# Hybrid attention and gated recurrence block with a convolutional feed-forward network

A Trainium2 kernel in Tile, and a series of changes to it. Each change is traced through the code, then its result is given.

The kernel streams its large weights as a list of `Part` objects: `run_stream` loads them on the sync queue into three raw slots, splits each into an F32R rounding `hi` and its remainder `lo`, and issues the TensorEngine matmuls of one k tile after another. Three products of rounded parts (four in `mm_cmp`) stand in for each full-precision product with these weights, and in every group but the last a `post` function empties the PSUM tile, or queues a task that does, when the group's k tiles end. Attention, recurrence and the input normalisation are generators in lanes; a lane traces its next step when the counter `now`, which grows by 655 for each 256-column tile, has reached its due time. The framework orders conflicting reads and writes by the order in which they were traced and hands a slot on when the last access of its tile is done. The last weight group keeps back half of its matmuls for row block 1, so that row block 0 is finished and stored while they run.

## The inputs

The reference program's inputs, by name, type and shape:

~~~text
x: float32 [1, 256, 2048]
g_mix: float32 [1, 2048]
w_in: float32 [1, 2048, 4632]
lru_conv_w: float32 [1, 4, 1024]
lru_conv_b: float32 [1, 1024]
lru_wa: float32 [1, 8, 128, 128]
lru_ba: float32 [1, 1024]
lru_wx: float32 [1, 8, 128, 128]
lru_bx: float32 [1, 1024]
lru_lambda: float32 [1, 1024]
cmp_pe_k: float32 [1, 32, 128]
cmp_w1_k: float32 [1, 4096, 128]
cmp_b1_k: float32 [1, 128]
cmp_w2_k: float32 [1, 128, 128]
cmp_pe_v: float32 [1, 32, 128]
cmp_w1_v: float32 [1, 4096, 128]
cmp_b1_v: float32 [1, 128]
cmp_w2_v: float32 [1, 128, 128]
g_lru_out: float32 [1, 1024]
g_attn_out: float32 [1, 1024]
w_out: float32 [1, 2048, 2048]
g_ffn: float32 [1, 2048]
w_up: float32 [1, 2048, 12288]
ffn_conv_w: float32 [1, 3, 6144]
ffn_conv_b: float32 [1, 6144]
w_down: float32 [1, 6144, 2048]
g_final: float32 [2048]
~~~

## The kernel

This version passes the check below.

~~~python
from collections import deque
from contextlib import ExitStack
import concourse.bass as bass
import concourse.tile as tile
from concourse import mybir
from concourse._compat import with_exitstack
from concourse.masks import make_causal_mask, make_identity
F32 = mybir.dt.float32
F32R = mybir.dt.float32r
AF = mybir.ActivationFunctionType
OP = mybir.AluOpType
AX = mybir.AxisListType
P = 128
S = 256
NB = S // P
D = 2048
KT = D // P
LRU = 1024
HEADS = 8
KVH = 2
GQA = HEADS // KVH
FF = 3 * D
NC = 15
CB = 32
CS = 16
EPS = 1e-6
NEG = -1e30
QSCALE = 128 ** -0.5
LOAD = 2048
PART = 1024
LOOK_LOAD = 5
LOOK_SPLIT = 2
FF_CUT = 3
TILE_NS = 655
TAIL = 8
C_X, C_G, C_Q, C_KC, C_VC, C_KS, C_VS, C_KW, C_VW, C_BG = (
    0, 1024, 2048, 3072, 3328, 3584, 3840, 4096, 4352, 4608)
class Part:
    def __init__(self, load, k0, nk, cols, mm, post):
        self.load, self.k0, self.nk, self.cols = load, k0, nk, cols
        self.mm, self.post, self.pre = mm, post, None
        self.hi = self.lo = None
class Lane:
    def __init__(self):
        self.tasks, self.due = deque(), 0
    def add(self, task):
        self.tasks.append(task)
    def run(self, now):
        while self.tasks and self.due <= now:
            try:
                self.due = max(self.due, now - TILE_NS) + next(self.tasks[0])
            except StopIteration:
                self.tasks.popleft()
    def drain(self):
        for t in self.tasks:
            for _ in t:
                pass
        self.tasks.clear()
@with_exitstack
def hymba_block(ctx, tc, x, g_mix, w_in, lru_conv_w, lru_conv_b, lru_wa, lru_ba, lru_wx, lru_bx, lru_lambda,
                cmp_pe_k, cmp_w1_k, cmp_b1_k, cmp_w2_k, cmp_pe_v, cmp_w1_v, cmp_b1_v, cmp_w2_v,
                g_lru_out, g_attn_out, w_out, g_ffn, w_up, ffn_conv_w, ffn_conv_b, w_down, g_final, out):
    nc = tc.nc
    PSUM = bass.MemoryType.PSUM
    pool = lambda name, bufs=1, **kw: ctx.enter_context(tc.tile_pool(name=name, bufs=bufs, **kw))
    cst = pool("cst")
    resp = pool("res")
    acts = pool("acts", 2 * KT // 4)
    rawp = pool("raw", 3)
    hip = pool("hi", 4)
    lop = pool("lo", 4)
    sm = pool("sm", 2)
    ev = pool("ev", 1)
    ps_mm = pool("ps_mm", 2, space=PSUM)
    ps_s = pool("ps_s", 2, space=PSUM)
    ps_t = pool("ps_t", 2, space=PSUM)
    mm = nc.tensor.matmul
    tt = nc.vector.tensor_tensor
    stt = nc.vector.scalar_tensor_tensor
    ts = nc.vector.tensor_scalar
    act = nc.scalar.activation
    ident = cst.tile([P, P], F32, name="ident")
    make_identity(nc, ident)
    xr = resp.tile([P, NB, D], F32, name="xr")
    x3 = x[0].rearrange("(b p) c -> p b c", p=P)
    def load_x(cg):
        nc.sync.dma_start(xr[:, :, cg * 512:(cg + 1) * 512], x3[:, :, cg * 512:(cg + 1) * 512])
    gm_row = cst.tile([KT, P], F32, name="gm_row")
    load_x(0)
    nc.scalar.dma_start(gm_row, g_mix[0].rearrange("(k p) -> k p", p=P))
    warm = rawp.tile([P, LOAD], F32, name="raw")[:, :256]
    nc.vector.memset(warm, 0.0)
    wps = ps_s.tile([P, 512], F32, name="s")
    for _ in range(6):
        mm(wps[:, :256], lhsT=warm[:, :P], rhs=warm, start=True, stop=True)
    mixctx, cmpctx = ExitStack(), ExitStack()
    mix = mixctx.enter_context(tc.tile_pool(name="mix", bufs=1))
    cmpp = cmpctx.enter_context(tc.tile_pool(name="cmpp", bufs=1))
    rows = cmpp.tile([98, P], F32, name="rows")
    frow = cmpp.tile([96, 2, P], F32, name="frow")
    perow = cmpp.tile([64, P], F32, name="perow")
    r128 = lambda v: v.rearrange("(k p) -> k p", p=P)
    def load_vectors():
        q = nc.gpsimd
        q.dma_start(perow[0:32], cmp_pe_k[0])
        q.dma_start(perow[32:64], cmp_pe_v[0])
        q.dma_start(rows[80:81], cmp_b1_k)
        q.dma_start(rows[81:82], cmp_b1_v)
        q.dma_start(rows[0:32], lru_conv_w[0].rearrange("t (k p) -> (t k) p", p=P))
        for r, v in ((32, lru_conv_b), (40, lru_ba), (48, lru_bx), (56, lru_lambda), (64, g_lru_out), (72, g_attn_out)):
            q.dma_start(rows[r:r + 8], r128(v[0]))
        q.dma_start(rows[82:98], r128(g_ffn[0]))
        q.dma_start(frow[:, 0], ffn_conv_w[0, 0:2].rearrange("t (k p) -> (t k) p", p=P))
        q.dma_start(frow[0:48, 1], r128(ffn_conv_w[0, 2]))
        q.dma_start(frow[48:96, 1], r128(ffn_conv_b[0]))
    load_vectors()
    ones = cst.tile([P, 1], F32, name="ones")
    nc.vector.memset(ones, 1.0)
    cmask = cst.tile([P, P], F32, name="cmask")
    make_causal_mask(nc, cmask, mask_val=NEG)
    cval = cst.tile([P, NB, NC], F32, name="cval")
    cneg = cst.tile([P, NB, NC], F32, name="cneg")
    nc.vector.memset(cval, 1.0)
    for b in range(NB):
        nc.gpsimd.affine_select(cval[:, b], cval[:, b], compare_op=OP.is_ge, fill=0.0, base=b * P - (CB - 1),
                                pattern=[[-CS, NC]], channel_multiplier=1)
    ts(cneg, cval, -1.0, -NEG, op0=OP.add, op1=OP.mult)
    gm = cst.tile([P, KT], F32, name="gm")
    vec = cst.tile([P, 98], F32, name="vec")
    fvec = cst.tile([P, 2, 96], F32, name="fvec")
    pe = cst.tile([P, 64], F32, name="pe")
    cols = lambda dst, src, n: (lambda t: (nc.tensor.transpose(t[:, :n], src, ident[:n, :n]),
                                           nc.vector.tensor_copy(dst, t[:, :n])))(ps_t.tile([P, 512], F32, name="pt"))
    cols(gm, gm_row, KT)
    conv_w = lambda tap, t: vec[:, tap * 8 + t:tap * 8 + t + 1]
    conv_b = lambda t: vec[:, 32 + t:33 + t]
    g_lru = lambda t: vec[:, 64 + t:65 + t]
    g_att = lambda t: vec[:, 72 + t:73 + t]
    g_ff = lambda t: vec[:, 82 + t:83 + t]
    f_w = lambda tap, t: fvec[:, tap // 2, (tap % 2) * 48 + t:(tap % 2) * 48 + t + 1]
    f_b = lambda t: fvec[:, 1, 48 + t:49 + t]
    def inv_sqrt(v, y):
        w = v.shape[-1]
        r = sm.tile([P, w], F32, name="rms_r")
        t = sm.tile([P, w], F32, name="rms_t")
        nc.vector.reciprocal(r, v)
        act(r, r, AF.Sqrt)
        if w == 1:
            stt(t, r, v, r, op0=OP.mult, op1=OP.mult)
        else:
            tt(t, r, r, op=OP.mult)
            tt(t, t, v, op=OP.mult)
        ts(t, t, -0.5, 1.5, op0=OP.mult, op1=OP.add)
        tt(y, r, t, op=OP.mult)
    def inv_rms(total, n, name):
        v = sm.tile(total.shape, F32, name="rms_v")
        y = cst.tile(total.shape, F32, name=name)
        ts(v, total, 1.0 / n, EPS, op0=OP.mult, op1=OP.add)
        inv_sqrt(v, y)
        return y
    def across(rs, name):
        t = ps_t.tile([P, 512], F32, name="pt")
        for b in range(NB):
            mm(t[:, b * P:(b + 1) * P], lhsT=rs[:, b:b + 1].to_broadcast([P, P]), rhs=ident, start=True, stop=True)
        r = cst.tile([P, S], F32, name=name)
        nc.vector.tensor_copy(r, t[:, :S])
        return r
    def over_pair(r):
        return r.unsqueeze(1).to_broadcast([P, 2, S])
    def split_new():
        return acts.tile([P, 4, 2, S], F32R, name="act")
    def scratch_new():
        return split_new().bitcast(F32)
    def two_parts(dst, src, gain=None):
        hi, lo = dst[:, 0], dst[:, 1]
        if gain is None:
            act(hi, src, AF.Copy)
            tt(lo, src, hi.bitcast(F32), op=OP.subtract)
        else:
            act(hi, src, AF.Copy, scale=gain)
            stt(lo, src, gain, hi.bitcast(F32), op0=OP.mult, op1=OP.subtract)
    def transpose_in(cg, g, dst):
        for pair in range(2):
            t = ps_t.tile([P, 512], F32, name="pt")
            for j in range(2):
                c = cg * 512 + (pair * 2 + j) * P
                for b in range(NB):
                    nc.tensor.transpose(t[:, j * S + b * P:j * S + (b + 1) * P], xr[:, b, c:c + P], ident)
            for j in range(2):
                i = pair * 2 + j
                two_parts(dst[:, i], t[:, j * S:(j + 1) * S], g(cg * 4 + i))
    junk = cst.tile([P, 512], mybir.dt.bfloat16, name="junk")
    def squares(dst, cg):
        for b in range(NB):
            act(junk, xr[:, b, cg * 512:(cg + 1) * 512], AF.Square, accum_out=dst[:, b, cg:cg + 1])
    parts = []
    lanes = {n: Lane() for n in ("x", "att", "lru", "gate")}
    def group(w, c0, ncols, kts, mm_fn, post, cuts=None, row0=0):
        part_k = PART // ncols
        load_k = LOAD // ncols // part_k * part_k
        cuts = cuts or [min(load_k, kts - k) for k in range(0, kts, load_k)]
        state, mine = {}, []
        for i, n in enumerate(cuts):
            k = sum(cuts[:i])
            src = w[row0 + k * P:row0 + (k + n) * P, c0:c0 + ncols].rearrange("(k p) c -> p k c", p=P)
            ld = {"src": src, "n": n, "cols": ncols, "k0": k, "tile": None, "room": None}
            for j in range(0, n, part_k):
                m = min(part_k, n - j)
                mine.append(Part(ld, k + j, m, ncols, (mm_fn, state, kts), post if k + j + m == kts else None))
        parts.extend(mine)
        return mine
    def emit_load(ld):
        size = ld["n"] * ld["cols"]
        room, at = ld["room"] or ({}, 0)
        t = room["t"] if at else rawp.tile([P, LOAD], F32, name="raw")
        room["t"] = t
        ld["tile"] = t[:, at:at + size].rearrange("p (k c) -> p k c", k=ld["n"])
        nc.sync.dma_start(ld["tile"], ld["src"])
    def emit_split(p):
        if p.pre:
            p.pre()
        i = p.k0 - p.load["k0"]
        src = p.load["tile"][:, i:i + p.nk].rearrange("p k c -> p (k c)")
        hi = hip.tile([P, PART], F32R, name="hi")
        lo = lop.tile([P, PART], F32R, name="lo")
        n = p.nk * p.cols
        act(hi[:, :n], src, AF.Copy)
        tt(lo[:, :n], src, hi[:, :n].bitcast(F32), op=OP.subtract)
        p.hi = hi[:, :n].rearrange("p (k c) -> p k c", k=p.nk)
        p.lo = lo[:, :n].rearrange("p (k c) -> p k c", k=p.nk)
    def run_stream():
        il = isp = 0
        now = 0
        for i, p in enumerate(parts):
            while il < len(parts) and il <= i + LOOK_LOAD:
                if parts[il].load["tile"] is None:
                    emit_load(parts[il].load)
                if il in on_load:
                    on_load[il]()
                il += 1
            while isp < len(parts) and isp <= i + (1 if i < 9 else LOOK_SPLIT if i < len(parts) - 9 else 3):
                emit_split(parts[isp])
                isp += 1
            fn, state, kts = p.mm
            for j in range(p.nk):
                fn(p, j, p.k0 + j, state, kts)
                now += TILE_NS * p.cols // 256
                if p.post and j == p.nk - 1:
                    p.post(state)
                for lane in lanes.values():
                    lane.run(now)
    on_load = {}
    def mm_weights_still_plain(src):
        def fn(p, j, k, st, kts):
            if k == 0:
                st["ps"] = ps_mm.tile([P, 2, 512], F32, name="mm")
            a = src(k)
            for m in range(2):
                o = st["ps"][:, m, :S]
                wh, wl = p.hi[:, j, m * P:(m + 1) * P], p.lo[:, j, m * P:(m + 1) * P]
                mm(o, lhsT=wh, rhs=a[:, 0], start=k == 0, stop=False)
                mm(o, lhsT=wh, rhs=a[:, 1], start=False, stop=False)
                mm(o, lhsT=wl, rhs=a[:, 0], start=False, stop=k == kts - 1)
        return fn
    def mm_weights_still(src):
        def fn(p, j, k, st, kts):
            if k == 0:
                st["ps"] = ps_mm.tile([P, 2, 512], F32, name="mm")
            a = src(k)
            last = k == kts - 1
            for m in range(2):
                o = st["ps"][:, m]
                wh, wl = p.hi[:, j, m * P:(m + 1) * P], p.lo[:, j, m * P:(m + 1) * P]
                both = lambda: mm(o, lhsT=wh, rhs=a.rearrange("p a s -> p (a s)"), start=k == 0, stop=last)
                if not last:
                    both()
                mm(o[:, S:], lhsT=wl, rhs=a[:, 0], start=False, stop=False)
                if last:
                    both()
        return fn
    def halves(dst, ps):
        t = ev.tile([P, 2, S], F32, name="ev")
        nc.scalar.copy(t, ps[:, :, S:])
        tt(dst, ps[:, :, :S], t, op=OP.add)
    def normed(a, rs):
        nc.gpsimd.tensor_tensor(a, a, over_pair(shared[rs]), op=OP.mult)
    def mm_weights_move(src):
        def fn(p, j, k, st, kts):
            if k == 0:
                st["ps"] = ps_mm.tile([P, 2, 512], F32, name="mm")
            for b in range(NB):
                moving(st["ps"][:, b, :p.cols], src(k), b, p, j, k, kts)
        return fn
    def moving(o, a, b, p, j, k, kts, keep=lambda ins: ins):
        h, l = a[:, 0, b * P:(b + 1) * P], a[:, 1, b * P:(b + 1) * P]
        keep(mm(o, lhsT=h, rhs=p.hi[:, j], start=k == 0, stop=False))
        mm(o, lhsT=h, rhs=p.lo[:, j], start=False, stop=False)
        mm(o, lhsT=l, rhs=p.hi[:, j], start=False, stop=k == kts - 1)
    xT = []
    xss = cst.tile([P, NB, 4], F32, name="xss")
    shared = {}
    def ready_x(cg):
        xT.append(split_new())
        transpose_in(cg, lambda k: gm[:, k:k + 1], xT[cg])
    def norm_x():
        for cg in range(4):
            squares(xss, cg)
            yield 2000
        cols(pe, perow, 64)
        cols(vec, rows, 98)
        cols(fvec[:, 0], frow[:, 0], 96)
        cols(fvec[:, 1], frow[:, 1], 96)
        tot = sm.tile([P, NB], F32, name="tot")
        nc.vector.tensor_reduce(tot, xss, axis=AX.X, op=OP.add)
        shared["rs"] = inv_rms(tot, D, "rs")
        yield 3000
        shared["rsb"] = across(shared["rs"], "rsb")
        rsq = cst.tile([P, S], F32, name="rsbq")
        nc.vector.tensor_scalar_mul(rsq, shared["rsb"], QSCALE)
        shared["rsbq"] = rsq
        rsh = cst.tile([P, NB], F32, name="rsh")
        nc.vector.tensor_scalar_mul(rsh, shared["rs"], 0.5)
        shared["rsh"] = rsh
        blocks(0)
        yield 1000
        blocks(1)
    tiles_of = lambda src: (lambda k: src[k // 4][:, k % 4])
    still_x, move_x = mm_weights_still_plain(tiles_of(xT)), mm_weights_move(tiles_of(xT))
    kcat = mix.tile([P, KVH, 2, S], F32, name="kcat")
    vnat = [mix.tile([P, NB, 2, 256], F32R, name=f"vnat{i}") for i in range(2)]
    qT = mix.tile([P, HEADS, S], F32, name="qT")
    gates = mix.tile([P, NB, 24], F32, name="gates")
    kcmp = mix.tile([P, KVH * NC], F32, name="kcmp")
    vcmp = [mix.tile([NC, KVH, P], F32R, name=f"vcmp{i}") for i in range(2)]
    kvc = cmpp.tile([P, 2, KVH, S], F32, name="kvc")
    w2 = cmpp.tile([P, 2, P], F32, name="w2")
    kbs = [cmpp.tile([P, CB, 2, KVH * NC], F32R, name=f"kbs{i}") for i in range(2)]
    NST = 4 * KVH * NC
    def post_cmp_in(which):
        def post(st):
            nc.vector.tensor_copy(kvc[:, which], st["ps"][:, :, :S])
        return post
    def blocks(which):
        nc.gpsimd.tensor_tensor(kvc[:, which], kvc[:, which], over_pair(shared["rsb"]), op=OP.mult)
        src = kvc[:, which].rearrange("p v (n l) -> p l v n", l=CS)
        kb = cmpp.tile([P, CB, KVH * NC], F32, name="kb")
        dst = kb.rearrange("p l (v n) -> p l v n", v=KVH)
        for half in range(2):
            for v in range(KVH):
                off = pe[:, which * CB + half * CS:which * CB + (half + 1) * CS]
                nc.gpsimd.tensor_tensor(dst[:, half * CS:(half + 1) * CS, v], src[:, :, v, half:half + NC],
                                        off.unsqueeze(2).to_broadcast([P, CS, NC]), op=OP.add)
        act(kbs[which][:, :, 0], kb, AF.Copy)
        tt(kbs[which][:, :, 1], kb, kbs[which][:, :, 0].bitcast(F32), op=OP.subtract)
    def mm_cmp(which):
        def fn(p, j, k, st, kts):
            if k % 2:
                return
            if k == 0:
                st["ps"] = ps_s.tile([P, 512], F32, name="s")
            o = st["ps"][:NST, :2 * P]
            w = kbs[which][:, k:k + 2].rearrange("p l a n -> p (l a n)")
            for m, src in enumerate((p.hi, p.lo)):
                mm(o, lhsT=w, rhs=src[:, j:j + 2].rearrange("p k c -> p (k c)"), start=k == 0 and m == 0,
                   stop=k == kts - 2 and m == 1)
        return fn
    def post_cmp(which):
        n = KVH * NC
        def post(st):
            lanes["x"].add(finish_cmp(st["ps"]))
        def finish_cmp(ps):
            ho = cmpp.tile([NST, 2 * P], F32, name="ho")
            nc.vector.tensor_copy(ho, ps[:NST, :2 * P])
            yield 2000
            t = ps_t.tile([P, 512], F32, name="pt")
            nc.tensor.transpose(t[:, :NST], ho[:, P:], ident[:NST, :NST])
            nc.tensor.transpose(t[:, :NST // 2], ho[:NST // 2, :P], ident[:NST // 2, :NST // 2])
            h = cmpp.tile([P, n], F32, name="h")
            nc.vector.tensor_reduce(h, t[:, :NST].rearrange("p (a n) -> p n a", a=4), axis=AX.X, op=OP.add)
            hT = cmpp.tile([P, n], F32, name="hT")
            act(hT, h, AF.Gelu_apprx_tanh, bias=vec[:, 80 + which:81 + which])
            yield 4000
            t = ps_t.tile([P, 512], F32, name="pt")
            if which == 0:
                mm(t[:, :n], lhsT=w2[:, 0], rhs=hT, start=True, stop=True)
                nc.vector.tensor_copy(kcmp, t[:, :n])
            else:
                for v in range(KVH):
                    o = t[:NC, v * P:(v + 1) * P]
                    mm(o, lhsT=hT[:, v * NC:(v + 1) * NC], rhs=w2[:, 1], start=True, stop=True)
                src = t[:NC, :KVH * P].rearrange("p (v d) -> p v d", v=KVH)
                act(vcmp[0], src, AF.Copy)
                tt(vcmp[1], src, vcmp[0].bitcast(F32), op=OP.subtract)
                cmpctx.close()
                open_mixers()
        return post
    def post_keys(br):
        def post(st):
            tt(kcat[:, :, br], st["ps"][:, :, :S], over_pair(shared["rsb"]), op=OP.mult)
        return post
    ready = set()
    def post_values(br):
        def post(st):
            ready.add(br)
            for b in range(NB):
                src, rs = st["ps"][:, b, :256], shared["rs"][:, b:b + 1]
                act(vnat[0][:, b, br], src, AF.Copy, scale=rs)
                stt(vnat[1][:, b, br], src, rs, vnat[0][:, b, br].bitcast(F32), op0=OP.mult, op1=OP.subtract)
            if br == 1:
                for b in range(NB):
                    act(gates[:, b], st["ps"][:, b, 256:280], AF.Tanh, scale=shared["rsh"][:, b:b + 1])
                ts(gates, gates, 0.5, 0.5, op0=OP.mult, op1=OP.add)
        return post
    def post_q(i):
        def post(st):
            tt(qT[:, 2 * i:2 * i + 2], st["ps"][:, :, :S], over_pair(shared["rsbq"]), op=OP.mult)
            if i % 2 == 1:
                yA.append(split_new())
                for b in range(NB):
                    lanes["att"].add(attention(i // 2, b))
        return post
    yA, yL = [], []
    att_sq = cst.tile([P, S], F32, name="att_sq")
    late = {}
    def open_mixers():
        late["at"] = mixctx.enter_context(tc.tile_pool(name="at", bufs=1))
        late["lr"] = mixctx.enter_context(tc.tile_pool(name="lr", bufs=1))
        lam = vec[:, 56:64]
        t = [sm.tile([P, 8], F32, name=f"sp{i}") for i in range(4)]
        sp = cst.tile([P, 8], F32, name="sp")
        stt(t[0], lam, -1.0, lam, op0=OP.mult, op1=OP.max)
        act(t[0], t[0], AF.Exp, scale=-1.0)
        ts(t[1], t[0], 2.0, None, op0=OP.add)
        nc.vector.reciprocal(t[1], t[1])
        tt(t[1], t[0], t[1], op=OP.mult)
        tt(t[2], t[1], t[1], op=OP.mult)
        ts(t[3], t[2], 1.0 / 17, None, op0=OP.mult)
        for n in (15, 13, 11, 9, 7, 5, 3):
            stt(t[3], t[3], 1.0 / n, t[2], op0=OP.add, op1=OP.mult)
        stt(t[3], t[3], 1.0, t[1], op0=OP.add, op1=OP.mult)
        ts(t[0], lam, -1.0, 0.0, op0=OP.mult, op1=OP.max)
        stt(sp, t[3], 2.0, t[0], op0=OP.mult, op1=OP.add)
        late["sp2"] = cst.tile([P, 8], F32, name="sp2")
        late["sp4n"] = cst.tile([P, 8], F32, name="sp4n")
        late["vh"] = cst.tile([P, 16], F32, name="vh")
        nc.vector.tensor_scalar_mul(late["sp2"], sp, 2.0)
        nc.vector.tensor_scalar_mul(late["sp4n"], sp, -4.0)
        nc.vector.tensor_scalar_mul(late["vh"], vec[:, 40:56], 0.5)
    def attention(g, b):
        while "at" not in late:
            yield TILE_NS
        at = late["at"]
        nk = b + 1
        qs = slice(b * P, (b + 1) * P)
        nm = sm.tile([P, GQA, 2], F32, name="nm")
        tot = sm.tile([P, GQA, 3], F32, name="at_tot")
        cf = sm.tile([P, GQA, 3], F32, name="cf")
        c = ps_s.tile([P, 512], F32, name="s")
        c4 = c[:, :GQA * 16].rearrange("p (h n) -> p h n", h=GQA)[:, :, :NC]
        for h in range(GQA):
            mm(c4[:, h], lhsT=qT[:, g * GQA + h, qs], rhs=kcmp[:, g * NC:(g + 1) * NC], start=True, stop=True)
        pc = at.tile([P, GQA, NC], F32, name="pc")
        cm = sm.tile([P, GQA], F32, name="cm")
        tt(pc, c4, cneg[:, b].unsqueeze(1).to_broadcast([P, GQA, NC]), op=OP.add)
        nc.vector.tensor_reduce(cm, pc, axis=AX.X, op=OP.max)
        tt(pc, pc, cm.unsqueeze(2).to_broadcast([P, GQA, NC]), op=OP.subtract)
        act(pc, pc, AF.Exp)
        nc.vector.tensor_reduce(tot[:, :, 0], pc, axis=AX.X, op=OP.add)
        tt(pc, pc, cval[:, b].unsqueeze(1).to_broadcast([P, GQA, NC]), op=OP.mult)
        yield 700
        w = nk * P
        hpb = 2 // nk
        pr = at.tile([P, GQA, 2, S], F32, name="pr")
        for h0 in range(0, GQA, hpb):
            s = ps_s.tile([P, 512], F32, name="s")
            s4 = s.rearrange("p (h r k) -> p h r k", h=hpb, r=2)
            for i in range(hpb):
                mm(s4[:, i], lhsT=qT[:, g * GQA + h0 + i, qs], rhs=kcat[:, g, :, :w], start=True, stop=True)
            diag = s4[:, :, :, w - P:].rearrange("p h r k -> p (h r) k")
            tt(diag, diag, cmask.unsqueeze(1).to_broadcast([P, hpb * 2, P]), op=OP.add)
            nc.vector.tensor_reduce(nm[:, h0:h0 + hpb], s4, axis=AX.X, op=OP.max, negate=True)
            for i in range(hpb):
                for r in range(2):
                    act(pr[:, h0 + i, r, :w], s4[:, i, r], AF.Exp, bias=nm[:, h0 + i, r:r + 1],
                        accum_out=tot[:, h0 + i, r + 1:r + 2])
            yield 1400
        yield 1000
        nc.vector.reciprocal(cf, tot)
        tt(cf, cf, gates[:, b, g * GQA * 3:(g + 1) * GQA * 3].rearrange("p (h r) -> p h r", r=3), op=OP.mult)
        tt(pc, pc, cf[:, :, 0:1].to_broadcast([P, GQA, NC]), op=OP.mult)
        for r in range(2):
            for h in range(GQA):
                (nc.gpsimd.tensor_scalar if r else ts)(pr[:, h, r, :w], pr[:, h, r, :w], cf[:, h, r + 1:r + 2], None, op0=OP.mult)
            yield 1500
        while len(ready) < 2:
            yield TILE_NS
        o = ps_s.tile([P, 512], F32, name="s")
        steps = [(r, k) for r in range(2) for k in range(nk)] + [None]
        before = None
        def weigh(job, first, last):
            kp, p, v = job
            mm(o, lhsT=v[0], rhs=p[0][:kp], start=first, stop=False)
            mm(o, lhsT=v[0], rhs=p[1][:kp], start=False, stop=False)
            mm(o, lhsT=v[1], rhs=p[0][:kp], start=False, stop=last)
        for n, step in enumerate(steps):
            t = ps_t.tile([P, 512], F32, name="pt")
            kp = P if step else NC
            for h in range(GQA):
                src = pr[:, h, step[0], step[1] * P:(step[1] + 1) * P] if step else pc[:, h]
                nc.tensor.transpose(t[:kp, h * P:(h + 1) * P], src, ident)
            pT = [at.tile([P, 512], F32R, name=f"pT{n % 2}{i}") for i in range(2)]
            act(pT[0][:kp], t[:kp], AF.Copy)
            tt(pT[1][:kp], t[:kp], pT[0][:kp].bitcast(F32), op=OP.subtract)
            if before:
                weigh(before, n == 1, False)
            before = kp, pT, [v[:, step[1], step[0], g * P:(g + 1) * P] if step else c[:, g] for v, c in zip(vnat, vcmp)]
            yield 2000
        weigh(before, False, True)
        yield 900
        sq = at.tile([P, 512], F32R, name="pT00").bitcast(F32)
        act(sq, o, AF.Square)
        for h in range(GQA):
            two_parts(yA[g][:, h, :, qs], o[:, h * P:(h + 1) * P], g_att(g * GQA + h))
        nc.gpsimd.tensor_tensor(sq[:, :256], sq[:, :256], sq[:, 256:], op=OP.add)
        nc.gpsimd.tensor_tensor(sq[:, :P], sq[:, :P], sq[:, P:256], op=OP.add)
        if g == 0:
            nc.gpsimd.tensor_copy(att_sq[:, qs], sq[:, :P])
        else:
            nc.gpsimd.tensor_tensor(att_sq[:, qs], att_sq[:, qs], sq[:, :P], op=OP.add)
        yield 1500
        if g == 1 and b == NB - 1:
            yield 5000
            shared["rsA"] = channel_rms(att_sq, "rsA")
    def channel_rms(sq, name):
        t = ps_t.tile([P, 512], F32, name="pt")
        for b in range(NB):
            mm(t[:, b:b + 1], lhsT=sq[:, b * P:(b + 1) * P], rhs=ones, start=True, stop=True)
        tot = sm.tile([P, NB], F32, name="tot")
        nc.vector.tensor_copy(tot, t[:, :NB])
        return inv_rms(tot, LRU, name)
    lru_sq = cst.tile([P, S], F32, name="lru_sq")
    halfway = []
    gated = []
    def post_lru_x(i):
        def post(st):
            xp = late["lr"].tile([P, 2, S + 3], F32, name="xp")
            nc.gpsimd.memset(xp[:, :, 0:3], 0.0)
            tt(xp[:, :, 3:], st["ps"][:, :, :S], over_pair(shared["rsb"]), op=OP.mult)
            lanes["lru"].add(lru(i, xp))
        return post
    def lru(i, xp):
        lr = late["lr"]
        if i % 2 == 0:
            halfway.append(scratch_new())
        mine = halfway[i // 2][:, (i % 2) * 2:(i % 2) * 2 + 2]
        q, iu = mine[:, :, 0], mine[:, :, 1]
        u, r, e = (lr.tile([P, 2, S], F32, name=n) for n in ("u", "r", "e"))
        wg = lr.tile([P, 2, 2, P], F32, name="wg")
        nc.gpsimd.dma_start(wg[:, 0], lru_wa[0, 2 * i:2 * i + 2].rearrange("h p e -> p h e"))
        nc.gpsimd.dma_start(wg[:, 1], lru_wx[0, 2 * i:2 * i + 2].rearrange("h p e -> p h e"))
        for m in range(2):
            t = 2 * i + m
            nc.gpsimd.tensor_scalar(u[:, m], xp[:, m, 0:S], conv_w(0, t), conv_b(t), op0=OP.mult, op1=OP.add)
            for tap in range(1, 4):
                stt(u[:, m], xp[:, m, tap:tap + S], conv_w(tap, t), u[:, m], op0=OP.mult, op1=OP.add)
            yield 1500
        yield 700
        for m in range(2):
            t = 2 * i + m
            gp = ps_t.tile([P, 512], F32, name="pt")
            for j in range(2):
                mm(gp[:, j * S:(j + 1) * S], lhsT=wg[:, j, m], rhs=u[:, m], start=True, stop=True)
            act(r[:, m], gp[:, :S], AF.Tanh, scale=0.5, bias=late["vh"][:, t:t + 1])
            act(iu[:, m], gp[:, S:], AF.Tanh, scale=0.5, bias=late["vh"][:, 8 + t:9 + t])
            act(e[:, m], r[:, m], AF.Exp, scale=late["sp4n"][:, t:t + 1], bias=late["sp4n"][:, t:t + 1])
            act(r[:, m], r[:, m], AF.Tanh, scale=late["sp2"][:, t:t + 1], bias=late["sp2"][:, t:t + 1])
            yield 1300
        stt(q, e, 1.0, r, op0=OP.add, op1=OP.mult)
        stt(iu, iu, 1.0, u, op0=OP.add, op1=OP.mult)
        yield 1300
    def post_lru_g(i):
        def post(st):
            gt = late["lr"].tile([P, 2, S], F32, name=f"gt{i}")
            tt(gt, st["ps"][:, :, :S], over_pair(shared["rsb"]), op=OP.mult)
            gated.append(gt)
            if i == 3:
                lanes["lru"].add(recurrence())
        return post
    def recurrence():
        room = scratch_new()
        ms = [room[:, :, h] for h in range(2)]
        for m, w in zip(ms, halfway):
            stt(m, w[:, :, 0], 2.0, w[:, :, 0], op0=OP.subtract, op1=OP.mult)
            nc.gpsimd.tensor_scalar(w[:, :, 0], w[:, :, 0], -1.0, 1.0, op0=OP.mult, op1=OP.add)
        yield 2600
        for m in ms:
            act(m, m, AF.Sqrt, scale=-0.25)
        yield 1500
        for m, w in zip(ms, halfway):
            tt(w[:, :, 1], w[:, :, 1], m, op=OP.mult)
            yield 1500
            for j in range(4):
                nc.vector.tensor_tensor_scan(m[:, j], w[:, j, 0], w[:, j, 1], 0.0, op0=OP.mult, op1=OP.add)
            yield 2000
        for gt in gated:
            act(gt, gt, AF.Gelu_apprx_tanh)
        yield 2000
        for i, gt in enumerate(gated):
            tt(gt, gt, ms[i // 2][:, (i % 2) * 2:(i % 2) * 2 + 2], op=OP.mult)
            if i % 2 == 0:
                yL.append(split_new())
            for m in range(2):
                two_parts(yL[i // 2][:, (i % 2) * 2 + m], gt[:, m], g_lru(2 * i + m))
            yield 1500
            for m in range(2):
                if i == 0 and m == 0:
                    nc.gpsimd.tensor_tensor(lru_sq, gt[:, 0], gt[:, 0], op=OP.mult)
                else:
                    nc.gpsimd.tensor_tensor(gt[:, m], gt[:, m], gt[:, m], op=OP.mult)
                    nc.gpsimd.tensor_tensor(lru_sq, lru_sq, gt[:, m], op=OP.add)
            yield 1000
        yield 5000
        shared["rsL"] = channel_rms(lru_sq, "rsL")
    hT = []
    hss = cst.tile([P, NB, 4], F32, name="hss")
    def post_out(kind, cg):
        def post(st):
            if cg == 0 and kind == 1:
                for lane in lanes.values():
                    lane.drain()
                mixctx.close()
            sl = slice(cg * 512, (cg + 1) * 512)
            for b in range(NB):
                stt(xr[:, b, sl], st["ps"][:, b], shared["rsL" if kind else "rsA"][:, b:b + 1], xr[:, b, sl], op0=OP.mult, op1=OP.add)
            if kind == 1:
                hT.append(split_new())
                transpose_in(cg, g_ff, hT[cg])
                squares(hss, cg)
                if cg == 3:
                    tot = sm.tile([P, NB], F32, name="tot")
                    nc.vector.tensor_reduce(tot, hss, axis=AX.X, op=OP.add)
                    shared["rsb2"] = across(inv_rms(tot, D, "rs2"), "rsb2")
                    late["ff"] = ctx.enter_context(tc.tile_pool(name="ff", bufs=2))
                    late["gf"] = pool("tail").tile([P, D], F32, name="gf")
                    nc.gpsimd.dma_start(late["gf"], bass.AP(tensor=g_final.tensor, offset=g_final.offset, ap=[[0, P], [1, D]]))
        return post
    FT = FF // P // FF_CUT
    aT = []
    fss = cst.tile([P, NB, 4], F32, name="fss")
    def post_up_u(t0):
        def post(st):
            ff = late["ff"]
            up = ff.tile([P, 2, S + 2], F32, name="up")
            cv = ff.tile([P, 2, S], F32, name="cv")
            nc.gpsimd.memset(up[:, :, 0:2], 0.0)
            halves(up[:, :, 2:], st["ps"])
            normed(up[:, :, 2:], "rsb2")
            for m in range(2):
                t = t0 + m
                ts(cv[:, m], up[:, m, 0:S], f_w(0, t), None, op0=OP.mult)
                stt(cv[:, m], up[:, m, 1:1 + S], f_w(1, t), cv[:, m], op0=OP.mult, op1=OP.add)
                stt(cv[:, m], up[:, m, 2:2 + S], f_w(2, t), cv[:, m], op0=OP.mult, op1=OP.add)
                act(cv[:, m], cv[:, m], AF.Gelu_apprx_tanh, bias=f_b(t))
            normed(cv, "rsb2")
            late["cv"] = cv
        return post
    def post_up_v(t0):
        def post(st):
            cv = late["cv"]
            i = t0 % FT
            if i % 4 == 0:
                aT.append(split_new())
            v = late["ff"].tile([P, 2, S], F32, name="v")
            halves(v, st["ps"])
            tt(v, v, cv, op=OP.mult)
            two_parts(aT[t0 // 4][:, i % 4:i % 4 + 2].rearrange("p k a s -> p a k s"), v)
        return post
    def post_down(piece, cg):
        sl = slice(cg * 512, (cg + 1) * 512)
        def post(st):
            tt(xr[:, :, sl], st["ps"], xr[:, :, sl], op=OP.add)
            if piece == FF_CUT - 1:
                squares(fss, cg)
                for b in range(NB):
                    nc.gpsimd.tensor_tensor(xr[:, b, sl], xr[:, b, sl], late["gf"][:, sl], op=OP.mult)
                if cg == 2:
                    nc.vector.tensor_reduce(fpre, fss[:, :, :3], axis=AX.X, op=OP.add)
                    ts(fpre, fpre, 1.0 / D, EPS, op0=OP.mult, op1=OP.add)
                    act(junk[:, 0:1], ones, AF.Sqrt)
        return post
    fpre = cst.tile([P, NB], F32, name="fpre")
    def mm_tail(p, j, k, st, kts):
        if k == 0:
            st["ps"] = [ps_s.tile([P, 512], F32, name="s") for _ in range(NB)]
            st["rest"] = []
        rest = k >= kts - TAIL
        def one(b, p, j, k):
            moving(st["ps"][b], last_act(k), b, p, j, k, kts, tc.keep_in_program_order)
        one(0, p, j, k)
        if rest:
            st["rest"].append((p, j, k))
        else:
            one(1, p, j, k)
        if k == kts - 1:
            finish(0, st)
            for q in st["rest"]:
                one(1, *q)
            finish(1, st)
    def finish(b, st):
        sl = slice(3 * 512, 4 * 512)
        h = xr[:, b, sl]
        v = sm.tile([P, 1], F32, name="fin_v")
        rs = sm.tile([P, 1], F32, name="fin_rs")
        tt(h, st["ps"][b], h, op=OP.add)
        act(junk, h, AF.Square, accum_out=fss[:, b, 3:4])
        ts(v, fss[:, b, 3:4], 1.0 / D, fpre[:, b:b + 1], op0=OP.mult, op1=OP.add)
        inv_sqrt(v, rs)
        o3 = out[0].rearrange("(b p) c -> p b c", p=P)
        act(xr[:, b, 0:512], xr[:, b, 0:512], AF.Copy, scale=rs)
        nc.vector.tensor_scalar_mul(xr[:, b, 512:1024], xr[:, b, 512:1024], rs)
        nc.sync.dma_start(o3[:, b, 0:1024], xr[:, b, 0:1024])
        act(xr[:, b, 1024:1536], xr[:, b, 1024:1536], AF.Copy, scale=rs)
        stt(h, h, rs, late["gf"][:, sl], op0=OP.mult, op1=OP.mult)
        nc.scalar.dma_start(o3[:, b, 1024:], xr[:, b, 1024:])
    wi, wo, wu, wd = w_in[0], w_out[0], w_up[0], w_down[0]
    def by_turns(a, b):
        n = len(parts) - len(a) - len(b)
        parts[n:] = [p for pair in zip(a, b) for p in pair]
    gk = group(wi, C_KC, 256, KT, still_x, post_cmp_in(0), cuts=[2, 2, 4, 4, 4])
    gv = group(wi, C_VC, 256, KT, still_x, post_cmp_in(1), cuts=[4, 4, 4, 4])
    by_turns(gk[1:], gv)
    for cg in range(4):
        gk[cg + (cg > 0)].pre = lambda cg=cg: ready_x(cg)
    at = 0
    for p in parts:
        at = at if at % LOAD else 0
        if not at:
            room = {}
        p.load["room"] = (room, at)
        at += p.nk * p.cols
    group(wi, C_KS, 256, KT, still_x, post_keys(0))
    by_turns(group(wi, C_KW, 256, KT, still_x, post_keys(1)),
             group(cmp_w1_k[0], 0, P, CB, mm_cmp(0), post_cmp(0)))
    still_q = lambda i: group(wi, C_Q + i * 256, 256, KT, still_x, post_q(i))
    by_turns(still_q(0), group(cmp_w1_v[0], 0, P, CB, mm_cmp(1), post_cmp(1)))
    group(wi, C_VW, 280, KT, move_x, post_values(1))
    still_q(1)
    group(wi, C_VS, 256, KT, move_x, post_values(0))
    still_q(2)
    still_q(3)
    for i in range(4):
        group(wi, C_X + i * 256, 256, KT, still_x, post_lru_x(i))
    for i in range(4):
        group(wi, C_G + i * 256, 256, KT, still_x, post_lru_g(i))
    for kind, src, row0 in ((0, yA, LRU), (1, yL, 0)):
        for cg in range(4):
            group(wo, cg * 512, 512, LRU // P, mm_weights_move(tiles_of(src)), post_out(kind, cg), row0=row0)
    still_h = mm_weights_still(tiles_of(hT))
    for piece in range(FF_CUT):
        for t0 in range(piece * FT, (piece + 1) * FT, 2):
            group(wu, t0 * P, 256, KT, still_h, post_up_u(t0))
            group(wu, FF + t0 * P, 256, KT, still_h, post_up_v(t0))
        last_act = lambda k, base=piece * FT // 4: aT[base + k // 4][:, k % 4]
        for cg in range(4):
            end = piece == FF_CUT - 1 and cg == 3
            group(wd, cg * 512, 512, FT, mm_tail if end else mm_weights_move(last_act),
                  None if end else post_down(piece, cg), row0=piece * FT * P)
    for cg in range(1, 4):
        on_load[2 * cg] = lambda cg=cg: load_x(cg)
    on_load[0] = lambda: lanes["x"].add(norm_x())
    lanes["x"].due = 6 * 4 * TILE_NS
    w2_load = lambda: [nc.gpsimd.dma_start(w2[:, i], w[0]) for i, w in enumerate((cmp_w2_k, cmp_w2_v))]
    on_load[9] = w2_load
    run_stream()
_INS = ['x', 'g_mix', 'w_in', 'lru_conv_w', 'lru_conv_b', 'lru_wa', 'lru_ba', 'lru_wx', 'lru_bx', 'lru_lambda',
        'cmp_pe_k', 'cmp_w1_k', 'cmp_b1_k', 'cmp_w2_k', 'cmp_pe_v', 'cmp_w1_v', 'cmp_b1_v', 'cmp_w2_v',
        'g_lru_out', 'g_attn_out', 'w_out', 'g_ffn', 'w_up', 'ffn_conv_w', 'ffn_conv_b', 'w_down', 'g_final']
_OUTS = [((1, S, D), 'float32')]
def kernel(**inputs):
    import numpy as _np
    import concourse.bacc as _bacc
    from concourse.bass_utils import run_bass_kernel_spmd as _run
    nc = _bacc.Bacc("TRN2", target_bir_lowering=False, num_devices=1)
    arrays, args = {}, []
    for name in _INS:
        a = _np.ascontiguousarray(inputs[name])
        arrays[f"in_{name}_dram"] = a
        args.append(nc.dram_tensor(f"in_{name}_dram", a.shape, mybir.dt.from_np(a.dtype), kind="ExternalInput").ap())
    for i, (shape, dtype) in enumerate(_OUTS):
        args.append(nc.dram_tensor(f"out_{i}_dram", shape, mybir.dt.from_np(_np.dtype(dtype)), kind="ExternalOutput").ap())
    with tile.TileContext(nc, schedule_with_timeline_sim=True) as tc:
        hymba_block(tc, *args)
    r = _run(nc, [arrays], core_ids=[0])
    return r.results[0]["out_0_dram"]
~~~

## The check

Each version is built for the chip and then run in the instruction-level simulator with its race detector on. The run must end, and the outputs must be finite and agree with the reference within bounds. A version can fail by a data race (a PSUM bank conflict among them), a semaphore race, a deadlock, NaN or inf, wrong values, a read of memory that it has not written, or a refusal by the build. The simulator fills memory that was never written with NaN and refuses most reads of bytes that still belong to an earlier tile. Tile gives a tile its slot at its first write; tiles of one tag take their slots in the order in which the code first writes them, while other ready work may be reordered; a deadlock over slots is found when the kernel is built.

## Change 1, to the kernel above

~~~diff
--- before.py
+++ after.py
@@ -413,7 +413,9 @@
         return post
     def post_q(i):
         def post(st):
-            tt(qT[:, 2 * i:2 * i + 2], st["ps"][:, :, :S], over_pair(shared["rsbq"]), op=OP.mult)
+            q = qT[:, 2 * i:2 * i + 2]
+            halves(q, st["ps"])
+            normed(q, "rsbq")
             if i % 2 == 1:
                 yA.append(split_new())
                 for b in range(NB):
~~~

The change makes post_q fill its qT slice with halves, which adds the two column halves of st["ps"], and then scale it in place with normed instead of one scaled tensor_tensor. Two things are to be checked: whether the columns of st["ps"] from S up that halves reads were written by still_x's matmuls, and whether normed scales qT by shared["rsbq"] before attention reads it.

`still_x` is `mm_weights_still_plain(tiles_of(xT))`, and all its matmuls go to `o = st["ps"][:, m, :S]`. Of the 512 columns in each of the two banks they write 0 to 255. `halves` begins with `nc.scalar.copy(t, ps[:, :, S:])`, which reads columns 256 to 511. The tile is taken from `ps_mm` at k = 0 and filled by this group alone. The groups traced earlier on `ps_mm` (KC, VC, KS and KW) also run on `still_x`, and the `mm_cmp` groups write to `ps_s`. The upper columns of both `ps_mm` slots have therefore never been written when `post_q(0)` copies them.

`normed` multiplies the slice in place by `over_pair(shared["rsbq"])`. `norm_x` sets that entry when `now` is 26855, the first query group starts at 52384, and `lanes["att"].add` stands below the scaling, so this order holds. The copy in front of it is already a read of unwritten PSUM; on the chip the sum would take in whatever the banks held.

Verdict: it reads memory that it has not written, or goes out of bounds.

Result: the version read memory that it had not written, or went out of bounds.

~~~text
RuntimeError: Attempt to read data for psum tensor mm_864 (id: 21) accessed memory that's uninitialized
~~~

## Change 2, to the kernel above

This one passes the check and is taken as given; a later change starts from it.

~~~diff
--- before.py
+++ after.py
@@ -250,18 +250,6 @@
                 for lane in lanes.values():
                     lane.run(now)
     on_load = {}
-    def mm_weights_still_plain(src):
-        def fn(p, j, k, st, kts):
-            if k == 0:
-                st["ps"] = ps_mm.tile([P, 2, 512], F32, name="mm")
-            a = src(k)
-            for m in range(2):
-                o = st["ps"][:, m, :S]
-                wh, wl = p.hi[:, j, m * P:(m + 1) * P], p.lo[:, j, m * P:(m + 1) * P]
-                mm(o, lhsT=wh, rhs=a[:, 0], start=k == 0, stop=False)
-                mm(o, lhsT=wh, rhs=a[:, 1], start=False, stop=False)
-                mm(o, lhsT=wl, rhs=a[:, 0], start=False, stop=k == kts - 1)
-        return fn
     def mm_weights_still(src):
         def fn(p, j, k, st, kts):
             if k == 0:
@@ -325,7 +313,7 @@
         yield 1000
         blocks(1)
     tiles_of = lambda src: (lambda k: src[k // 4][:, k % 4])
-    still_x, move_x = mm_weights_still_plain(tiles_of(xT)), mm_weights_move(tiles_of(xT))
+    still_x, move_x = mm_weights_still(tiles_of(xT)), mm_weights_move(tiles_of(xT))
     kcat = mix.tile([P, KVH, 2, S], F32, name="kcat")
     vnat = [mix.tile([P, NB, 2, 256], F32R, name=f"vnat{i}") for i in range(2)]
     qT = mix.tile([P, HEADS, S], F32, name="qT")
@@ -413,7 +401,9 @@
         return post
     def post_q(i):
         def post(st):
-            tt(qT[:, 2 * i:2 * i + 2], st["ps"][:, :, :S], over_pair(shared["rsbq"]), op=OP.mult)
+            q = qT[:, 2 * i:2 * i + 2]
+            halves(q, st["ps"])
+            normed(q, "rsbq")
             if i % 2 == 1:
                 yA.append(split_new())
                 for b in range(NB):
@@ -447,8 +437,6 @@
         nc.vector.tensor_scalar_mul(late["sp4n"], sp, -4.0)
         nc.vector.tensor_scalar_mul(late["vh"], vec[:, 40:56], 0.5)
     def attention(g, b):
-        while "at" not in late:
-            yield TILE_NS
         at = late["at"]
         nk = b + 1
         qs = slice(b * P, (b + 1) * P)
~~~

## Change 3, to the kernel above

~~~diff
--- before.py
+++ after.py
@@ -91,7 +91,7 @@
     warm = rawp.tile([P, LOAD], F32, name="raw")[:, :256]
     nc.vector.memset(warm, 0.0)
     wps = ps_s.tile([P, 512], F32, name="s")
-    for _ in range(6):
+    for _ in range(4):
         mm(wps[:, :256], lhsT=warm[:, :P], rhs=warm, start=True, stop=True)
     mixctx, cmpctx = ExitStack(), ExitStack()
     mix = mixctx.enter_context(tc.tile_pool(name="mix", bufs=1))
@@ -144,7 +144,7 @@
         r = sm.tile([P, w], F32, name="rms_r")
         t = sm.tile([P, w], F32, name="rms_t")
         nc.vector.reciprocal(r, v)
-        act(r, r, AF.Sqrt)
+        tc.keep_in_program_order(act(r, r, AF.Sqrt))
         if w == 1:
             stt(t, r, v, r, op0=OP.mult, op1=OP.mult)
         else:
@@ -192,7 +192,8 @@
     junk = cst.tile([P, 512], mybir.dt.bfloat16, name="junk")
     def squares(dst, cg):
         for b in range(NB):
-            act(junk, xr[:, b, cg * 512:(cg + 1) * 512], AF.Square, accum_out=dst[:, b, cg:cg + 1])
+            tc.keep_in_program_order(
+                act(junk, xr[:, b, cg * 512:(cg + 1) * 512], AF.Square, accum_out=dst[:, b, cg:cg + 1]))
     parts = []
     lanes = {n: Lane() for n in ("x", "att", "lru", "gate")}
     def group(w, c0, ncols, kts, mm_fn, post, cuts=None, row0=0):
@@ -726,23 +727,20 @@
     def by_turns(a, b):
         n = len(parts) - len(a) - len(b)
         parts[n:] = [p for pair in zip(a, b) for p in pair]
+        for p, q in zip(parts[n::2], parts[n + 1::2]):
+            room = {}
+            p.load["room"], q.load["room"] = (room, 0), (room, p.nk * p.cols)
+    halves_of = [4] * (KT // 4)
     gk = group(wi, C_KC, 256, KT, still_x, post_cmp_in(0), cuts=[2, 2, 4, 4, 4])
-    gv = group(wi, C_VC, 256, KT, still_x, post_cmp_in(1), cuts=[4, 4, 4, 4])
+    gv = group(wi, C_VC, 256, KT, still_x, post_cmp_in(1), cuts=halves_of)
     by_turns(gk[1:], gv)
     for cg in range(4):
         gk[cg + (cg > 0)].pre = lambda cg=cg: ready_x(cg)
-    at = 0
-    for p in parts:
-        at = at if at % LOAD else 0
-        if not at:
-            room = {}
-        p.load["room"] = (room, at)
-        at += p.nk * p.cols
     group(wi, C_KS, 256, KT, still_x, post_keys(0))
-    by_turns(group(wi, C_KW, 256, KT, still_x, post_keys(1)),
-             group(cmp_w1_k[0], 0, P, CB, mm_cmp(0), post_cmp(0)))
-    still_q = lambda i: group(wi, C_Q + i * 256, 256, KT, still_x, post_q(i))
-    by_turns(still_q(0), group(cmp_w1_v[0], 0, P, CB, mm_cmp(1), post_cmp(1)))
+    with_cmp = lambda g, w, which: by_turns(g, group(w[0], 0, P, CB, mm_cmp(which), post_cmp(which), cuts=[8] * (CB // 8)))
+    with_cmp(group(wi, C_KW, 256, KT, still_x, post_keys(1), cuts=halves_of), cmp_w1_k, 0)
+    still_q = lambda i, cuts=None: group(wi, C_Q + i * 256, 256, KT, still_x, post_q(i), cuts=cuts)
+    with_cmp(still_q(0, halves_of), cmp_w1_v, 1)
     group(wi, C_VW, 280, KT, move_x, post_values(1))
     still_q(1)
     group(wi, C_VS, 256, KT, move_x, post_values(0))
~~~

The change issues four warm-up matmuls, keeps the Sqrt and Square activations in program order, and pairs the loads of by_turns into shared raw tiles. Two things are to be checked: whether each pair's offsets stay disjoint within one raw tile and its three slots can always be freed, and whether the kept order of those activations forms no cycle with other dependencies.

Every load that `by_turns` pairs has one part, since cuts of 4 at 256 columns and of 8 at 128 columns equal `part_k`. Such a load takes 1024 of a raw tile's 2048 columns. The second of a pair starts at `p.nk * p.cols`, which is 1024, or 512 behind the two-tile load of `gk[1]`. The ranges are 0–1024 and 1024–2048, or 0–512 and 512–1536: disjoint. `warm`, the lone load of `gk[0]` and the first pair fill three slots; the second pair takes `warm`'s after its four matmuls. The third pair's load is traced just before the split of `gk[0]` and waits for it, but that split needs only its own load and empty `hi` and `lo` slots. Later, loading part i + 5 reuses a tile ending at part i, whose split an earlier pass traced.

Each kept activation is pinned as soon as it is traced. Sqrt follows the reciprocal that writes `r`; Square follows the writes to `xr`. The first is traced at `now` 15720, long after that one forward wait, and data edges run from earlier to later code, so no cycle forms.

Verdict: it passes the check.

Result: the version passed the check.

## Change 4, on top of change 3

~~~diff
--- before.py
+++ after.py
@@ -31,7 +31,7 @@
 LOOK_LOAD = 5
 LOOK_SPLIT = 2
 FF_CUT = 3
-TILE_NS = 655
+PACE = 655
 TAIL = 8
 C_X, C_G, C_Q, C_KC, C_VC, C_KS, C_VS, C_KW, C_VW, C_BG = (
     0, 1024, 2048, 3072, 3328, 3584, 3840, 4096, 4352, 4608)
@@ -48,7 +48,7 @@
     def run(self, now):
         while self.tasks and self.due <= now:
             try:
-                self.due = max(self.due, now - TILE_NS) + next(self.tasks[0])
+                self.due = max(self.due, now - PACE) + next(self.tasks[0])
             except StopIteration:
                 self.tasks.popleft()
     def drain(self):
@@ -144,7 +144,7 @@
         r = sm.tile([P, w], F32, name="rms_r")
         t = sm.tile([P, w], F32, name="rms_t")
         nc.vector.reciprocal(r, v)
-        tc.keep_in_program_order(act(r, r, AF.Sqrt))
+        act(r, r, AF.Sqrt)
         if w == 1:
             stt(t, r, v, r, op0=OP.mult, op1=OP.mult)
         else:
@@ -245,7 +245,7 @@
             fn, state, kts = p.mm
             for j in range(p.nk):
                 fn(p, j, p.k0 + j, state, kts)
-                now += TILE_NS * p.cols // 256
+                now += PACE * p.cols // 256
                 if p.post and j == p.nk - 1:
                     p.post(state)
                 for lane in lanes.values():
@@ -449,7 +449,7 @@
         nc.vector.tensor_scalar_mul(late["vh"], vec[:, 40:56], 0.5)
     def attention(g, b):
         while "at" not in late:
-            yield TILE_NS
+            yield PACE
         at = late["at"]
         nk = b + 1
         qs = slice(b * P, (b + 1) * P)
@@ -494,7 +494,7 @@
                 (nc.gpsimd.tensor_scalar if r else ts)(pr[:, h, r, :w], pr[:, h, r, :w], cf[:, h, r + 1:r + 2], None, op0=OP.mult)
             yield 1500
         while len(ready) < 2:
-            yield TILE_NS
+            yield PACE
         o = ps_s.tile([P, 512], F32, name="s")
         steps = [(r, k) for r in range(2) for k in range(nk)] + [None]
         before = None
@@ -555,22 +555,33 @@
             halfway.append(scratch_new())
         mine = halfway[i // 2][:, (i % 2) * 2:(i % 2) * 2 + 2]
         q, iu = mine[:, :, 0], mine[:, :, 1]
-        u, r, e = (lr.tile([P, 2, S], F32, name=n) for n in ("u", "r", "e"))
-        wg = lr.tile([P, 2, 2, P], F32, name="wg")
+        u = lr.tile([P, 2, S], F32, name="u")
+        u2 = [lr.tile([P, 2, S], F32R, name=f"u{n}") for n in range(2)]
+        e = lr.tile([P, 2, S], F32, name=f"gt{i}")
+        r = q
+        wg2 = [lr.tile([P, 2, 2, P], F32R, name=f"wg{n}") for n in range(2)]
+        wg = q.rearrange("p j (h e) -> p j h e", h=2)
         nc.gpsimd.dma_start(wg[:, 0], lru_wa[0, 2 * i:2 * i + 2].rearrange("h p e -> p h e"))
         nc.gpsimd.dma_start(wg[:, 1], lru_wx[0, 2 * i:2 * i + 2].rearrange("h p e -> p h e"))
+        act(wg2[0], wg, AF.Copy)
+        tt(wg2[1], wg, wg2[0].bitcast(F32), op=OP.subtract)
         for m in range(2):
             t = 2 * i + m
             nc.gpsimd.tensor_scalar(u[:, m], xp[:, m, 0:S], conv_w(0, t), conv_b(t), op0=OP.mult, op1=OP.add)
             for tap in range(1, 4):
                 stt(u[:, m], xp[:, m, tap:tap + S], conv_w(tap, t), u[:, m], op0=OP.mult, op1=OP.add)
+            act(u2[0][:, m], u[:, m], AF.Copy)
+            tt(u2[1][:, m], u[:, m], u2[0][:, m].bitcast(F32), op=OP.subtract)
             yield 1500
         yield 700
         for m in range(2):
             t = 2 * i + m
             gp = ps_t.tile([P, 512], F32, name="pt")
             for j in range(2):
-                mm(gp[:, j * S:(j + 1) * S], lhsT=wg[:, j, m], rhs=u[:, m], start=True, stop=True)
+                o = gp[:, j * S:(j + 1) * S]
+                mm(o, lhsT=wg2[0][:, j, m], rhs=u2[0][:, m], start=True, stop=False)
+                mm(o, lhsT=wg2[0][:, j, m], rhs=u2[1][:, m], start=False, stop=False)
+                mm(o, lhsT=wg2[1][:, j, m], rhs=u2[0][:, m], start=False, stop=True)
             act(r[:, m], gp[:, :S], AF.Tanh, scale=0.5, bias=late["vh"][:, t:t + 1])
             act(iu[:, m], gp[:, S:], AF.Tanh, scale=0.5, bias=late["vh"][:, 8 + t:9 + t])
             act(e[:, m], r[:, m], AF.Exp, scale=late["sp4n"][:, t:t + 1], bias=late["sp4n"][:, t:t + 1])
@@ -766,7 +777,7 @@
     for cg in range(1, 4):
         on_load[2 * cg] = lambda cg=cg: load_x(cg)
     on_load[0] = lambda: lanes["x"].add(norm_x())
-    lanes["x"].due = 6 * 4 * TILE_NS
+    lanes["x"].due = 6 * 4 * PACE
     w2_load = lambda: [nc.gpsimd.dma_start(w2[:, i], w[0]) for i, w in enumerate((cmp_w2_k, cmp_w2_v))]
     on_load[9] = w2_load
     run_stream()
~~~

The change renames TILE_NS to PACE, unpins the Sqrt, and has lru split u and the gate weights into F32R pairs, staging weights in q and placing e under tag gt{i}. Two things are to be checked: whether lru(i) finishes with e before post_lru_g(i) writes its gt{i}, and whether wg2 is filled from q before r, the same bytes, is written.

`e` and the later gate tile share tag `gt{i}` of `lr`, which has one slot. The last read of `e` is `stt(q, e, 1.0, r, op0=OP.add, op1=OP.mult)`, reached after yields of 2·1500 + 700 + 2·1300 = 6300. Groups are 16·655 = 10480 apart, so each `lru(i)` ends within the next group. `post_lru_g(i)` stands 64 tiles behind `post_lru_x(i)`; its write is traced after that read and takes the released slot.

Two DMAs fill `wg[:, 0]` and `wg[:, 1]`, which are views of `q`. `act(wg2[0], wg, AF.Copy)` and the subtraction into `wg2[1]` read them in the task's first step. `r` is first written by the Tanh three yields later, on bytes the framework tracks, so it follows both reads. The closing `stt` writes `q` over `r` element for element. In `gp`, the three products for j = 0 end before the start of j = 1; the Trainium skill's PSUM page says that such a start clears status bits of the bank, not data, so the finished half stays.

Verdict: it passes the check.

Result: the version passed the check.

## Change 5, on top of change 2

~~~diff
--- before.py
+++ after.py
@@ -326,7 +326,7 @@
     NST = 4 * KVH * NC
     def post_cmp_in(which):
         def post(st):
-            nc.vector.tensor_copy(kvc[:, which], st["ps"][:, :, :S])
+            halves(kvc[:, which], st["ps"])
         return post
     def blocks(which):
         nc.gpsimd.tensor_tensor(kvc[:, which], kvc[:, which], over_pair(shared["rsb"]), op=OP.mult)
@@ -384,12 +384,11 @@
         return post
     def post_keys(br):
         def post(st):
-            tt(kcat[:, :, br], st["ps"][:, :, :S], over_pair(shared["rsb"]), op=OP.mult)
-        return post
-    ready = set()
+            halves(kcat[:, :, br], st["ps"])
+            normed(kcat[:, :, br], "rsb")
+        return post
     def post_values(br):
         def post(st):
-            ready.add(br)
             for b in range(NB):
                 src, rs = st["ps"][:, b, :256], shared["rs"][:, b:b + 1]
                 act(vnat[0][:, b, br], src, AF.Copy, scale=rs)
@@ -437,6 +436,8 @@
         nc.vector.tensor_scalar_mul(late["sp4n"], sp, -4.0)
         nc.vector.tensor_scalar_mul(late["vh"], vec[:, 40:56], 0.5)
     def attention(g, b):
+        while "at" not in late:
+            yield TILE_NS
         at = late["at"]
         nk = b + 1
         qs = slice(b * P, (b + 1) * P)
@@ -478,10 +479,8 @@
         tt(pc, pc, cf[:, :, 0:1].to_broadcast([P, GQA, NC]), op=OP.mult)
         for r in range(2):
             for h in range(GQA):
-                (nc.gpsimd.tensor_scalar if r else ts)(pr[:, h, r, :w], pr[:, h, r, :w], cf[:, h, r + 1:r + 2], None, op0=OP.mult)
+                ts(pr[:, h, r, :w], pr[:, h, r, :w], cf[:, h, r + 1:r + 2], None, op0=OP.mult)
             yield 1500
-        while len(ready) < 2:
-            yield TILE_NS
         o = ps_s.tile([P, 512], F32, name="s")
         steps = [(r, k) for r in range(2) for k in range(nk)] + [None]
         before = None
@@ -533,7 +532,8 @@
         def post(st):
             xp = late["lr"].tile([P, 2, S + 3], F32, name="xp")
             nc.gpsimd.memset(xp[:, :, 0:3], 0.0)
-            tt(xp[:, :, 3:], st["ps"][:, :, :S], over_pair(shared["rsb"]), op=OP.mult)
+            halves(xp[:, :, 3:], st["ps"])
+            normed(xp[:, :, 3:], "rsb")
             lanes["lru"].add(lru(i, xp))
         return post
     def lru(i, xp):
@@ -569,7 +569,8 @@
     def post_lru_g(i):
         def post(st):
             gt = late["lr"].tile([P, 2, S], F32, name=f"gt{i}")
-            tt(gt, st["ps"][:, :, :S], over_pair(shared["rsb"]), op=OP.mult)
+            halves(gt, st["ps"])
+            normed(gt, "rsb")
             gated.append(gt)
             if i == 3:
                 lanes["lru"].add(recurrence())
@@ -729,13 +730,11 @@
     group(wi, C_KS, 256, KT, still_x, post_keys(0))
     by_turns(group(wi, C_KW, 256, KT, still_x, post_keys(1)),
              group(cmp_w1_k[0], 0, P, CB, mm_cmp(0), post_cmp(0)))
-    still_q = lambda i: group(wi, C_Q + i * 256, 256, KT, still_x, post_q(i))
-    by_turns(still_q(0), group(cmp_w1_v[0], 0, P, CB, mm_cmp(1), post_cmp(1)))
+    by_turns(group(wi, C_VS, 256, KT, move_x, post_values(0)),
+             group(cmp_w1_v[0], 0, P, CB, mm_cmp(1), post_cmp(1)))
     group(wi, C_VW, 280, KT, move_x, post_values(1))
-    still_q(1)
-    group(wi, C_VS, 256, KT, move_x, post_values(0))
-    still_q(2)
-    still_q(3)
+    for i in range(4):
+        group(wi, C_Q + i * 256, 256, KT, still_x, post_q(i))
     for i in range(4):
         group(wi, C_X + i * 256, 256, KT, still_x, post_lru_x(i))
     for i in range(4):
~~~

The change extends halves to the remaining still_x posts, moves both value groups ahead of all query groups, replaces the ready wait with that order, and restores the late["at"] wait. Two things are to be checked: whether both branches of vnat are written before attention's weigh reads them, and whether shared["rs"] and shared["rsb"] are set before the first posts that use them.

`post_values(br)` writes branch `br` of both `vnat` tiles for each row block. Branch 0 belongs to the VS group, now taken by turns with `cmp_w1_v`; branch 1 belongs to VW, which follows. The four query groups come after both. Attention tasks are added only in `post_q(1)` and `post_q(3)`, so every `weigh` is traced after all the `act` and `stt` writes to `vnat`, and the framework places its reads behind them. No waiting loop is needed for that.

`norm_x` starts at `now` 24·655 = 15720. After four yields of 2000 its fifth step sets `shared["rs"]` at 24235, and after 3000 more the sixth sets `rsb` and `rsbq` at 26855. `post_cmp_in` uses neither. The first post that uses `rsb` is `post_keys(0)`, at the end of 32 + 16 tiles, 31440; `post_values(0)` reads `rs` two pairs of groups later. The columns from S up that `halves` adds are written too, because `both` in `mm_weights_still` covers all 512 columns of `o`.

Verdict: it passes the check.

Result: the version passed the check.

## Change 6, to the kernel above

~~~diff
--- before.py
+++ after.py
@@ -338,7 +338,7 @@
     NST = 4 * KVH * NC
     def post_cmp_in(which):
         def post(st):
-            nc.vector.tensor_copy(kvc[:, which], st["ps"][:, :, :S])
+            halves(kvc[:, which], st["ps"])
         return post
     def blocks(which):
         nc.gpsimd.tensor_tensor(kvc[:, which], kvc[:, which], over_pair(shared["rsb"]), op=OP.mult)
@@ -545,7 +545,8 @@
         def post(st):
             xp = late["lr"].tile([P, 2, S + 3], F32, name="xp")
             nc.gpsimd.memset(xp[:, :, 0:3], 0.0)
-            tt(xp[:, :, 3:], st["ps"][:, :, :S], over_pair(shared["rsb"]), op=OP.mult)
+            halves(xp[:, :, 3:], st["ps"])
+            normed(xp[:, :, 3:], "rsb")
             lanes["lru"].add(lru(i, xp))
         return post
     def lru(i, xp):
~~~

The change makes post_cmp_in and post_lru_x add the two column halves of st["ps"] with halves, the latter then scaling xp in place with normed. Two things are to be checked: whether xp[:, :, 3:] is fully scaled by shared["rsb"] before lru reads it, and whether the columns of st["ps"] from S up were written by the matmuls of still_x.

In `post_lru_x` the memset writes columns 0 to 2 of `xp`, `halves` writes `xp[:, :, 3:]`, and `normed` multiplies that same range by `over_pair(shared["rsb"])`. `lanes["lru"].add(lru(i, xp))` is the next line, so each read of `xp` in `lru` is traced after the scaling and ordered behind it. `norm_x` has set `rsb` at `now` 26855, many groups earlier. This place holds.

`still_x` is built by `mm_weights_still_plain`, whose matmuls all target `o = st["ps"][:, m, :S]`: columns 0 to 255 of each 512-column bank. `halves` starts with `nc.scalar.copy(t, ps[:, :, S:])` and so reads columns 256 to 511, which no matmul of the group writes. `post_cmp_in(0)` meets this first, at tile 28 of the stream, when nothing at all has written those columns of `ps_mm`; the warm-up matmuls used `ps_s`. `post_lru_x` carries the same fault, but its groups come much later. The first copy reads unwritten PSUM, and on the chip leftover data would enter `kvc`.

Verdict: it reads memory that it has not written, or goes out of bounds.

Result: the version read memory that it had not written, or went out of bounds.

~~~text
RuntimeError: Attempt to read data for psum tensor mm_207 (id: 5) accessed memory that's uninitialized
~~~

## Change 7, to the kernel above

~~~diff
--- before.py
+++ after.py
@@ -447,8 +447,6 @@
         nc.vector.tensor_scalar_mul(late["sp4n"], sp, -4.0)
         nc.vector.tensor_scalar_mul(late["vh"], vec[:, 40:56], 0.5)
     def attention(g, b):
-        while "at" not in late:
-            yield TILE_NS
         at = late["at"]
         nk = b + 1
         qs = slice(b * P, (b + 1) * P)
@@ -492,8 +490,6 @@
             for h in range(GQA):
                 (nc.gpsimd.tensor_scalar if r else ts)(pr[:, h, r, :w], pr[:, h, r, :w], cf[:, h, r + 1:r + 2], None, op0=OP.mult)
             yield 1500
-        while len(ready) < 2:
-            yield TILE_NS
         o = ps_s.tile([P, 512], F32, name="s")
         steps = [(r, k) for r in range(2) for k in range(nk)] + [None]
         before = None
~~~

The change removes attention's two waiting loops, the one for late["at"] and the one for both entries of ready. Two things are to be checked: whether open_mixers has set late["at"] before the first attention task starts, and whether post_values has written both branches of vnat before weigh reads them under the lanes' pacing.

`finish_cmp` of the value branch is added when its group ends, at `now` 73328 (32 + 16 tiles of 655, then twice 16·655 + 32·327). With yields of 2000 and 4000 its third step, which calls `open_mixers`, falls at 79056, inside the VW group with its 716 per tile. `post_q(1)` adds the first attention task at 84784 + 10480 = 95264. `late["at"]` is set by then, so this loop was not needed.

`post_values(1)` has run at 84784, but the VS group follows `still_q(1)`, so `post_values(0)` runs at 95264 + 16·655 = 105744. The first attention task starts at 95264 with its due time counted from 94609. Its yields up to the second pass over `steps` are 700, 1400, 1400, 1000, 1500, 1500 and 2000, together 9500. That pass is due at 104109 and runs at 104434, after VS's fourteenth tile. There `weigh` multiplies by `v[0]`, branch 0 of `vnat[0]`, two tiles before its only writer is traced. The matmul is ordered before that write and reads SBUF that nothing has written.

Verdict: it reads memory that it has not written, or goes out of bounds.

Result: the version read memory that it had not written, or went out of bounds.

~~~text
RuntimeError: Attempt to read data for sbuf tensor vnat0_153 (id: 24) accessed memory that's uninitialized
~~~

## Change 8, on top of change 5

~~~diff
--- before.py
+++ after.py
@@ -436,8 +436,6 @@
         nc.vector.tensor_scalar_mul(late["sp4n"], sp, -4.0)
         nc.vector.tensor_scalar_mul(late["vh"], vec[:, 40:56], 0.5)
     def attention(g, b):
-        while "at" not in late:
-            yield TILE_NS
         at = late["at"]
         nk = b + 1
         qs = slice(b * P, (b + 1) * P)
~~~

The change removes the loop in which attention yields until late holds "at". Two things are to be checked: whether finish_cmp of the value branch has run open_mixers before the lane starts the first attention task, and whether kcmp and vcmp are written before attention's matmuls read them.

The value branch of the compression ends with the VS pairing, at `now` 20960 + 10480 + 2·(16·655 + 32·327) = 73328. `post_cmp(1)` adds `finish_cmp` there and the x lane, empty by then, takes its first step at once. The second step is due at 74673 and the third at 78673; with 716 per VW tile they run at 74760 and 79056. The third step ends in `open_mixers()`, which sets `late["at"]`. VW ends at 84784, and the first two query groups end at 95264 and 105744. `post_q(1)`, at 105744, is the first to add attention tasks, so the key has been present for more than 26000 when the first one reads it. The removed loop never yielded.

`kcmp` is written in the third step of the key branch, whose group ended at 52384 and whose yields sum to 6000. `vcmp[0]` and `vcmp[1]` are written in the step at 79056, above `open_mixers()`. Both are traced before any attention matmul, and the framework orders those reads behind the writes.

Verdict: it passes the check.

Result: the version passed the check.
